# A change to a kernel

A Trainium2 kernel in Tile. Each change is traced through the code before it is run; then its result is given, and at the end why.

## The reference

~~~python
import numpy as np
def setup_inputs():
    batch, heads, seq, dim = 8, 12, 512, 64
    depth = int(np.log2(seq))
    return {
        "Q": np.random.randn(batch, heads, seq, dim).astype(np.float32),
        "K": np.random.randn(batch, heads, seq, dim).astype(np.float32),
        "V": np.random.randn(batch, heads, seq, dim).astype(np.float32),
    }
def reference(Q: np.ndarray, K: np.ndarray, V: np.ndarray) -> np.ndarray:
    batch, heads, seq, dim = Q.shape
    scale = 1.0 / np.sqrt(dim)
    mask = np.zeros((seq, seq))
    for i in range(seq):
        mask[i, i] = 1
        parent = i
        while parent > 0:
            parent = (parent - 1) // 2
            mask[i, parent] = 1
    scores = np.einsum('bhqd,bhkd->bhqk', Q, K) * scale
    scores = scores + (1 - mask) * (-1e9)
    weights = np.exp(scores - np.max(scores, axis=-1, keepdims=True))
    weights = weights / (np.sum(weights, axis=-1, keepdims=True) + 1e-10)
    return np.einsum('bhqk,bhkd->bhqd', weights, V).astype(np.float32)
import numpy as _np_drawn
_drawn = setup_inputs
def setup_inputs():
    _np_drawn.random.seed(105976188)
    return _drawn()
~~~

## The kernel

This version passes the check below.

~~~python
from contextlib import ExitStack
import numpy as np
import ml_dtypes
import concourse.bass as bass
import concourse.tile as tile
from concourse import bass_utils, mybir
from concourse._compat import with_exitstack
CODE = 2048.0
CODE_ROWS = 40
CODE_BITS = 16
NOUT = 10
BEHIND = 64
LANES = 8
COARSE = range(1, 12)
COARSE_K = range(1, 12)
BESIDE = {"K": range(3, 12), "Q": range(3, 12)}
K_BY_POOL = range(6, 12)
UNITS = (
    ("A", 0), ("B", 0), ("L", 3), ("L", 1), ("A", 3), ("B", 3),
    ("T", 0), ("T", 3), ("T", 2), ("T", 1),
    ("A", 2), ("B", 2), ("L", 0), ("L", 2), ("A", 1), ("B", 1),
)
ROWS = {"T": 0, "L": 32, "A": 64, "B": 96}
TOP = 6
TILE2 = (0, 12, 10, 2)
SELF = (2, 3, 2, 3)
ORDER = (2, 0, 3, 1)
PLACE = (1, 3, 0, 2)
def _psum_unit(u):
    return 9 * (u % 2) + u // 2
def _slot_layout(t):
    found = sorted((_psum_unit(u), ROWS[kind]) for u, (kind, s) in enumerate(UNITS) if s == t)
    return [r for _, r in found], [u for u, _ in found]
def _runs_layout(t):
    found = sorted(
        (u % 8 + 9 * (u < 8), ROWS[kind] // 32) for u, (kind, s) in enumerate(UNITS) if s == t
    )
    units, kinds = [p for p, _ in found], [k for _, k in found]
    for first in range(8):
        for x in range(-3, 4):
            for y in range(-3, 4):
                blocks = [first, first + y, first + x, first + x + y]
                if min(blocks) >= 0 and max(blocks) < 8 and [b % 4 for b in blocks] == kinds:
                    return units, (first, x, y)
    raise AssertionError(kinds)
def _nodes(u0):
    return np.concatenate(
        [4 * (ROWS[kind] + np.arange(32)) + t for kind, t in UNITS[u0:u0 + 4]]
    )
def _path(n):
    return [1.0 if c == "1" else -1.0 for c in bin(n + 1)[3:]]
def _mask_codes():
    k1 = np.zeros((64, 128), np.float32)
    q1 = np.zeros((64, 4, 128), np.float32)
    k2 = np.zeros((64, 128), np.float32)
    q2 = np.zeros((64, 4, 128), np.float32)
    for c, node in enumerate(_nodes(TOP)):
        path = _path(node)
        assert len(path) <= 7
        k1[:len(path), c] = np.array(path) * CODE
        k1[7, c] = -len(path) * CODE
    def bits(place):
        return np.array([1.0 if place >> n & 1 else -1.0 for n in range(5)])
    for c in range(128):
        block, place = divmod(c, 32)
        row = 5 * (block // 2)
        k2[row:row + 5, c] = bits(place) * CODE
        k2[10 + block, c] = CODE
    for t in range(4):
        for p in range(128):
            node = 4 * p + t
            path = _path(node)[:7]
            q1[:len(path), PLACE[t], p] = path
            q1[7, PLACE[t], p] = 1.0
            if p < 32:
                continue
            up = [node]
            while up[-1] > 0:
                up.append((up[-1] - 1) // 2)
            q2[10:14, PLACE[t], p] = -7.0
            tile_nodes = _nodes(TILE2[SELF[t] if p < 64 else t])
            found = [divmod(c, 32) for c in range(128) if tile_nodes[c] in up]
            assert len({block // 2 for block, _ in found}) == len(found)
            for block, place in found:
                row = 5 * (block // 2)
                q2[row:row + 5, PLACE[t], p] = bits(place)
                q2[10 + block, PLACE[t], p] = -5.0
    return np.concatenate([k1, q1.reshape(64, -1), k2, q2.reshape(64, -1)], axis=1)
EYE = ((0, 1, 2), (2, 3, 2), (6, -2, -1), (0, 3, 2), (1, 2, 1))
def _eye_twice():
    return np.concatenate([np.eye(128, dtype=np.float32)] * 2, axis=1)
@with_exitstack
def kernel_body(
    ctx: ExitStack,
    tc: tile.TileContext,
    Q: bass.AP,
    K: bass.AP,
    V: bass.AP,
    out: bass.AP,
):
    nc = tc.nc
    B, H, S, D = Q.shape
    P = nc.NUM_PARTITIONS
    assert S == 512 and D == 64 and P == 128 and (B * H) % 4 == 0
    scale = float(1.0 / np.sqrt(D))
    NH = B * H
    NQ = NH // 4
    NP = 2 * NQ
    KB, VB = 8, 16
    GP = KB // 2
    assert NH % VB == 0
    fp32 = mybir.dt.float32
    bf16 = mybir.dt.bfloat16
    AF = mybir.ActivationFunctionType
    ALU = mybir.AluOpType
    Qr = Q.rearrange("b h (p t) d -> p (b h) (t d)", t=4)
    Kr = K.rearrange("b h (p t) d -> p (b h) (t d)", t=4)
    Vr = V.rearrange("b h (p t) d -> p (b h) (t d)", t=4)
    Qc = Q.rearrange("b h (p s) d -> (b h p) (s d)", s=16)
    Kc = K.rearrange("b h (p s) d -> (b h p) (s d)", s=16)
    Or = out.rearrange("b h (p t) d -> p (b h) (t d)", t=4)
    perm_dram = nc.inline_tensor(_eye_twice().astype(ml_dtypes.bfloat16), name="tree_eye")
    code_dram = nc.inline_tensor(
        _mask_codes()[0:CODE_BITS].astype(ml_dtypes.bfloat16), name="tree_codes"
    )
    ctx.enter_context(tc.manual_schedule())
    consts = ctx.enter_context(tc.tile_pool(name="consts", bufs=1))
    loads = ctx.enter_context(tc.tile_pool(name="loads", bufs=3))
    beside = ctx.enter_context(tc.tile_pool(name="beside", bufs=2))
    vloads = ctx.enter_context(tc.tile_pool(name="vloads", bufs=3))
    work = ctx.enter_context(tc.tile_pool(name="work", bufs=2))
    etpool = ctx.enter_context(tc.tile_pool(name="etpool", bufs=3))
    small = ctx.enter_context(tc.tile_pool(name="small", bufs=4))
    opool = ctx.enter_context(tc.tile_pool(name="opool", bufs=NOUT))
    olast = ctx.enter_context(tc.tile_pool(name="olast", bufs=GP))
    psS = ctx.enter_context(tc.tile_pool(name="psS", bufs=1, space=bass.MemoryType.PSUM))
    psT = ctx.enter_context(tc.tile_pool(name="psT", bufs=1, space=bass.MemoryType.PSUM))
    psO = ctx.enter_context(tc.tile_pool(name="psO", bufs=1, space=bass.MemoryType.PSUM))
    ptile = consts.tile([P, 256], bf16)
    codes = consts.tile([P, 1280], bf16)
    qcoarse = consts.tile([P, 2, 4, 4, 32], bf16)
    mixed = consts.tile([P, 2, 4, 8, 4], bf16)
    first = {}
    for name, src in (("K", Kr), ("Q", Qr)):
        first[name] = olast.tile([P, 2, 4, D], fp32, name="ol")
    def first_load(eng, name, src):
        eng.dma_start(
            out=first[name][:, :, :, :].rearrange("p h t d -> p h (t d)"), in_=src[:, 0:2, :]
        )
    first_load(nc.sync, "K", Kr)
    nc.scalar.dma_start(out=ptile[:, :], in_=perm_dram.ap())
    first_load(nc.scalar, "Q", Qr)
    nc.vector.memset(codes[0:64, :], 0.0)
    nc.sync.dma_start(out=codes[0:CODE_BITS, :], in_=code_dram.ap())
    eye = ptile[:, 0:256]
    def eye_blocks(first, x, y, eye=eye):
        return bass.AP(
            eye.tensor, eye.offset + 32 * first,
            [list(eye.ap[0]), [32 * x, 2], [32 * y, 2], [1, 32]],
        )
    runs = [
        (units, eye_blocks(*blocks, mixed[:, :, :, :, :].rearrange("p n k r h -> p (n k r h)")))
        for units, blocks in map(_runs_layout, range(4))
    ]
    qperm, *perms = [eye_blocks(*e) for e in EYE]
    k1code = codes[:, 0:128]
    q1code = codes[:, 128:640]
    k2code = codes[:, 640:768]
    q2code = codes[:, 768:1280]
    idle = consts.tile([P, 512], bf16)
    nc.vector.memset(idle[:, :], 0.0)
    warm = small.tile([P, 1], fp32, name="warm")
    nc.vector.memset(warm[:, :], 0.0)
    nc.scalar.activation(out=warm[:, :], in_=warm[:, :], func=AF.Exp, scale=scale)
    nc.scalar.copy(out=codes[64:64 + CODE_ROWS, :], in_=codes[0:CODE_ROWS, :])
    NV = 2
    NE = 3
    vts, e2s = [], []
    for n in range(NE):
        e2_n = consts.tile([P, 2, 4, 128], bf16, name=f"e2_{n}")
        nc.vector.memset(e2_n[:, :, :, 0:32], 0.0)
        e2s.append(e2_n)
    for n in range(NV):
        vt_n = consts.tile([P, VB, 5, D + 2], bf16, name=f"vt{n}")
        nc.vector.memset(vt_n[:, :, :, D:D + 1], 1.0)
        vts.append(vt_n)
    def head(i, a):
        g, x = divmod(i, GP)
        return KB * g + GP * a + x if g in COARSE else 2 * i + a
    def eye_order():
        for n in range(2):
            src = eye[:, 0:128].rearrange("p (h k r) -> p k r h", h=4, k=4)
            nc.gpsimd.tensor_copy(out=mixed[:, n, :, :, :], in_=src)
    def code_order(rows):
        for n, code in enumerate((q1code, q2code)):
            src = code[rows:rows + CODE_ROWS, :].rearrange("r (t p x) -> r x t p", t=4, x=4)
            nc.gpsimd.tensor_copy(out=qcoarse[rows:rows + CODE_ROWS, n, :, :, :], in_=src)
    qsts, ksts, vsts = {}, {}, {}
    issued = {(name, h) for name in ("kst", "qst") for h in (0, 1)}
    qTs, kTs, kqps, obs, ets, ofs = {}, {}, {}, {}, {}, {}
    def load(kept, pool, name, size, src, h0, n):
        b = h0 // size
        issued.update((name, h) for h in range(h0, h0 + n))
        if b not in kept:
            kept[b] = pool.tile([P, size, 4, D], bf16, name=name)
        return nc.gpsimd.dma_start(
            out=kept[b][:, h0 % size:h0 % size + n, :, :].rearrange("p h t d -> p h (t d)"),
            in_=src[:, h0:h0 + n, :],
        )
    def load_coarse(kept, name, src, h0, n):
        assert n == KB
        issued.update((name, h) for h in range(h0, h0 + n))
        to = kept[h0 // KB] = loads.tile([P, 2, 16, D], bf16, name=name)
        return nc.gpsimd.dma_start(
            out=to[:, :, :, :].rearrange("p g s d -> p g (s d)"),
            in_=src[32 * h0:32 * (h0 + n), :].rearrange("(g r) c -> r g c", g=2),
        )
    def load_k(h0, n):
        if h0 // KB in COARSE_K:
            return load_coarse(ksts, "kst", Kc, h0, n)
        return load(ksts, loads, "kst", KB, Kr, h0, n)
    def load_q(h0, n):
        if h0 // KB in COARSE:
            return load_coarse(qsts, "qst", Qc, h0, n)
        return load(qsts, loads, "qst", KB, Qr, h0, n)
    def load_v(h0, n):
        return load(vsts, vloads, "vst", VB, Vr, h0, n)
    def spread(copy, o, part, h0, h1):
        vt, vst = vts[o % NV][:, :, :, :], vsts[o][:, :, :, :]
        assert all(("vst", VB * o + h) in issued for h in range(h0, h1))
        vt, vst = vt.bitcast(mybir.dt.uint32), vst.bitcast(mybir.dt.uint32)
        w = D // 2
        if part < 4:
            first, slot, step = ((2, 0, 3), (2, 2, -1), (1, 3, -3), (1, 1, 1))[part]
            src = vst[32:64, h0:h1, slot, :]
            src = bass.AP(
                src.tensor, src.offset, [list(src.ap[0]), list(src.ap[1]), [step * w, 2], [1, w]]
            )
            dst = vt[32 * part:32 * part + 32, h0:h1, first:first + 3:2, 0:w]
        elif part < 6:
            r = part - 4
            src = vst[64:128, h0:h1, r:3 + r:2, :]
            dst = vt[64 * r:64 * r + 64, h0:h1, 1 + r:4 + r:2, 0:w]
        else:
            j = part - 6
            src = vst[0:32, h0:h1, UNITS[TOP + j][1], :]
            dst = vt[32 * j:32 * j + 32, h0:h1, 0, 0:w]
        return copy(out=dst, in_=src)
    def spread_top(o, h0=0, h1=VB):
        for part in range(6, 10):
            spread(nc.gpsimd.tensor_copy, o, part, h0, h1)
        for part in ((), (4, 5), (4, 5), (4, 5, 2))[min(o, 3)]:
            spread(nc.gpsimd.tensor_copy, o, part, h0, h1)
    besides = {}
    def lay_beside(copy, name, g):
        kept = (ksts if name == "K" else qsts)[g]
        to = besides[name, g] = beside.tile([P, GP, 4, 2, D], bf16, name=f"{name}beside")
        dst = to[:, :, :, :, :].bitcast(mybir.dt.uint32)
        src = kept[:, :, :, :].bitcast(mybir.dt.uint32)
        if g not in COARSE:
            src = src.rearrange("p (x a) t w -> p x t a w", a=2)
        elif name == "Q" or g in COARSE_K:
            src = src.rearrange("p a s w -> p s a w")
        else:
            src = src.rearrange("p (a x) t w -> p (x t) a w", a=2)
        if g in COARSE:
            dst = dst.rearrange("p x t a w -> p (x t) a w")
        copy(out=dst, in_=src)
    def lay_q(g):
        lay_beside(nc.gpsimd.tensor_copy, "Q", g)
    def lay_early(g):
        lay_beside(nc.gpsimd.tensor_copy, "K", g)
    halves_of, every = [slice(64 * a, 64 * a + 64) for a in range(2)], slice(0, P)
    def turned(name, g, t, both, single):
        if g in BESIDE[name]:
            return [(every, both(besides[name, g]).rearrange("p a d -> p (a d)"))]
        return [(halves_of[a], single(a)) for a in range(2)]
    def transpose_one(dst, rows, units, src, perm):
        step = units[1] - units[0]
        if units[2] - units[1] == step:
            dst = dst[rows, units[0]:units[3] + 1:step, :]
        else:
            gap = units[2] - units[0]
            dst = dst[rows, units[0]:units[0] + 2 * gap, :].rearrange(
                "p (x y) c -> p x y c", x=2
            )[:, :, 0:2, :]
        nc.tensor.transpose(out=dst, in_=src, identity=perm)
    def transpose_keys(i, kqp, half):
        g, x = divmod(i, GP)
        assert all(("kst", head(i, a)) in issued for a in range(2))
        for t in range(4):
            for rows, src in turned(
                "K", g, t, lambda b: b[:, x, t, :, :], lambda a: ksts[g][:, head(i, a) % KB, t, :]
            ):
                transpose_one(kqp[:, half, :, :], rows, _slot_layout(t)[1], src, perms[t])
    def transpose_rows(i, x):
        g = i // GP
        for half in range(2):
            j = 2 * x + half
            for t, (units, perm) in enumerate(runs):
                for rows, src in turned(
                    "K", g, t, lambda b: b[:, j, t, :, :], lambda a: ksts[g][:, a, 4 * j + t, :]
                ):
                    dst = kqps[i][rows, half, units[0], :]
                    dst = bass.AP(
                        dst.tensor, dst.offset,
                        [list(dst.ap[0])] + [[32 * (u - units[0]), 2] for u in units[2:0:-1]] + [[1, 32]],
                    )
                    nc.tensor.transpose(out=dst, in_=src, identity=perm)
    def transpose_coarse(i):
        g, x = divmod(i, GP)
        kqps[i] = kqps[i - 1] if x == 3 else psT.tile([P, 2, 32, 32], bf16, name="kqp")
        if x < 2 and g in COARSE_K:
            assert all(("kst", h) in issued for h in range(KB * g, KB * g + KB))
            return transpose_rows(i, x)
        if x < 2:
            for half in range(2):
                transpose_keys(GP * g + 2 * x + half, kqps[i], half)
            return
        assert all(("qst", h) in issued for h in range(KB * g, KB * g + KB))
        for half in range(2):
            for y, t in enumerate(ORDER):
                four = 2 * x - 4 + half
                for rows, src in turned(
                    "Q", g, t, lambda b: b[:, four, t, :, :], lambda a: qsts[g][:, a, 4 * four + t, :]
                ):
                    u = 16 * half + y
                    dst = kqps[i][rows, x - 2, u:u + 13:4, :]
                    nc.tensor.transpose(out=dst, in_=src, identity=eye[:, 0:128])
    def transpose(i, halves=(0, 1)):
        g = i // GP
        if g in COARSE:
            return transpose_coarse(i)
        if 0 in halves:
            kqps[i] = psT.tile([P, 2, 32, 32], bf16, name="kqp")
            transpose_keys(i, kqps[i], 0)
        assert all(("qst", h) in issued for h in (2 * i, 2 * i + 1))
        for y, t in enumerate(ORDER if 1 in halves else ()):
            for rows, src in turned(
                "Q", g, t, lambda b: b[:, i % GP, t, :, :], lambda a: qsts[g][:, 2 * i % KB + a, t, :]
            ):
                units = [2 * y, 2 * y + 1, 2 * y + 9, 2 * y + 10]
                transpose_one(kqps[i][:, 1, :, :], rows, units, src, qperm)
    kqgs = {}
    def key_columns(i):
        whole = kqgs[i // GP][:, 0, :, :, :].rearrange("p x u c -> p (x u c)")
        return whole.rearrange("p (n j) -> p n j", j=16)
    def evac(i):
        g, x = divmod(i, GP)
        if x == 0 and g in COARSE_K:
            kqgs[g] = work.tile([P, 2, GP, 16, 32], bf16, name="kq")
        elif x == 0:
            kqgs[g] = work.tile([P, GP, 2, 16, 32], bf16, name="kq")
        if g in COARSE_K:
            dst = kqgs[g][:, 1, 2 * (x % 2):2 * (x % 2) + 2, :, :]
        elif g in COARSE:
            dst = kqgs[g][:, 2 * (x % 2):2 * (x % 2) + 2, x // 2, :, :]
        else:
            dst = kqgs[g][:, x, :, :, :]
        if g in COARSE and x >= 2:
            dst = kqgs[g][:, 1, :, :, :].rearrange("p k u c -> p (k u c)")
            src = kqps[i][:, :, :, :].rearrange("p k u c -> p (k u c)")
            return nc.vector.tensor_copy(out=dst, in_=src) if x == 3 else None
        if g in COARSE_K:
            src = kqps[i][:, :, 9, :]
            src = bass.AP(
                src.tensor, src.offset,
                [list(src.ap[0]), [-9 * 32, 2], [4, 64], [1024, 2], [1, 4]],
            )
            dst = key_columns(i)[:, :, 8 * x:8 * x + 8].rearrange("p (g n) (j h) -> p g n j h", g=2, j=2)
            return nc.vector.tensor_copy(out=dst, in_=src)
        src = kqps[i][:, :, 0:18, :]
        src = bass.AP(
            src.tensor, src.offset,
            [list(src.ap[0]), [1024, 2], [32, 8], [9 * 32, 2], [1, 32]],
        )
        nc.vector.tensor_copy(
            out=dst.rearrange("p k (x y) c -> p k x y c", y=2), in_=src
        )
    def keys(i, a, u):
        g, x = divmod(i, GP)
        if g in COARSE_K:
            whole = kqgs[g][64 * a:64 * a + 64, 0, :, :, :].rearrange("p x u c -> p (x u c)")
            return whole[:, 128 * u + x:128 * (u + 4):GP]
        return kqgs[g][64 * a:64 * a + 64, x, 0, u:u + 4, :].rearrange("p u c -> p (u c)")
    def columns(g, whole, lo, hi):
        whole = whole.rearrange("p (x c) -> p x c", x=4)
        if g in COARSE:
            return whole[:, :, lo // 4:hi // 4]
        return whole.rearrange("p x c -> p (x c)")[:, lo:hi]
    def queries(i, a, lo, hi):
        g, x = divmod(i, GP)
        rows = slice(64 * a, 64 * a + 64)
        if g in COARSE:
            every_four = kqgs[g][rows, 1, :, :, :] if g in COARSE_K else kqgs[g][rows, :, 1, :, :]
            return every_four[:, :, 4 * x:4 * x + 4, :].rearrange("p x t c -> p x (t c)")[
                :, :, lo // 4:hi // 4
            ]
        return kqgs[g][rows, x, 1, :, :].rearrange("p u c -> p (u c)")[:, lo:hi]
    def query_codes(i, a, n, lo, hi):
        g = i // GP
        rows = slice(64 * a, 64 * a + CODE_ROWS)
        if g in COARSE:
            whole = qcoarse[rows, n, :, :, :].rearrange("p x t c -> p (x t c)")
        else:
            whole = (q1code, q2code)[n][rows, :]
        return columns(g, whole, lo, hi)
    def scores1(i):
        g = i // GP
        sp = psS.tile([P, 2, 512], fp32, name="s1")
        for a in range(2):
            nc.tensor.matmul(
                out=columns(g, sp[:, a, :], 0, 512), lhsT=k1code[64 * a:64 * a + CODE_ROWS, :],
                rhs=query_codes(i, a, 0, 0, 512), start=True, stop=False,
            )
        for a in range(2):
            nc.tensor.matmul(
                out=columns(g, sp[:, a, :], 0, 512), lhsT=keys(i, a, TOP),
                rhs=queries(i, a, 0, 512), start=False, stop=True,
            )
        et = etpool.tile([P, 2, 4, 128], bf16, name="e1")
        if g in COARSE:
            dst = et[:, :, :, :].rearrange("p a t (c x) -> p a (t c) x", x=4)
            src = sp[:, :, :].rearrange("p a (x c) -> p a c x", x=4)
        else:
            dst = et[:, :, :, :].rearrange("p a t c -> p (a t c)")
            src = sp[:, :, :].rearrange("p a c -> p (a c)")
        nc.scalar.activation(out=dst, in_=src, func=AF.Exp, scale=scale)
        ets[i] = et
    def scores2(i):
        g = i // GP
        sp = psS.tile([P, 2, 4, 128], fp32, name="s2")
        flat = sp[:, :, :, :].rearrange("p a t c -> p a (t c)")
        for a in range(2):
            nc.tensor.matmul(
                out=columns(g, flat[:, a, :], 32, 512), lhsT=k2code[64 * a:64 * a + CODE_ROWS, :],
                rhs=query_codes(i, a, 1, 32, 512), start=True, stop=False,
            )
        for t, lo, hi in ((2, 32, 192), (0, 192, 256), (3, 288, 448), (1, 448, 512)):
            for a in range(2):
                nc.tensor.matmul(
                    out=columns(g, flat[:, a, :], lo, hi), lhsT=keys(i, a, TILE2[t]),
                    rhs=queries(i, a, lo, hi), start=False, stop=t == 1,
                )
        dst, src = e2s[i % NE][:, :, :, 32:128], sp[:, :, :, 32:128]
        if g in COARSE:
            src = sp[:, :, :, :].rearrange("p a x (t c) -> p a t c x", t=4)[:, :, :, 8:32, :]
            pieces = [
                (dst[:, a, :, :].rearrange("p t (c x) -> p t c x", x=4), src[:, a, :, :, :])
                for a in range(2)
            ]
        else:
            pieces = [
                (dst.rearrange("p a t c -> p (a t) c"), src.rearrange("p a t c -> p (a t) c"))
            ]
        for dst, src in pieces:
            nc.scalar.activation(out=dst, in_=src, func=AF.Exp, scale=scale)
    def values(i):
        if i < NP - 1:
            obs[i] = ob = psO.tile([P, 2, 512], fp32, name="ob")
        else:
            obs[i] = ob = psS.tile([P, 2, 512], fp32, name="s1")
        e1, e2, vt = ets[i], e2s[i % NE], vts[(2 * i // VB) % NV]
        def product(e, a, t, tile_v, lo=0, hi=128, **flags):
            nc.tensor.matmul(
                out=ob[lo:hi, a, 65 * t:65 * t + 65],
                lhsT=e[:, a, PLACE[t], lo:hi],
                rhs=vt[:, head(i, a) % VB, tile_v, 0:D + 1],
                **flags,
            )
        def halves(a):
            for t in (0, 1):
                product(e2, a, t, 1 + SELF[t], 0, 64, start=False, stop=t == 1)
                product(e2, a, t, 1 + t, 64, 128, start=False, stop=t == 1)
        for a in range(2):
            for t in range(4):
                product(e1, a, t, 0, start=t == 0, stop=False)
            for t in (2, 3):
                product(e2, a, t, 1 + t, start=False, stop=False)
            if i == NP - 1:
                halves(a)
        if i < NP - 1:
            for a in range(2):
                halves(a)
    def norm(i):
        g = i // GP
        if i >= NP - GP:
            ofs[i] = olast.tile([P, 2, 4, D], fp32, name="ol")
        elif i % GP == 0:
            ofs[g] = opool.tile([P, KB, 4, D], fp32, name="of")
        o4 = obs[i][:, :, 0:260].rearrange("p a (t c) -> p a t c", c=D + 1)
        rec = small.tile([P, 2, 4, 1], fp32, name="rec")
        first, last = head(i, 0) % KB, head(i, 1) % KB
        for a, n in ((0, 2),) if i < NP - 1 else ((0, 1), (1, 1)):
            nc.vector.reciprocal(out=rec[:, a:a + n, :, :], in_=o4[:, a:a + n, :, D:D + 1])
            if i >= NP - GP:
                dst = ofs[i][:, a:a + n, :, :]
            elif n == 2:
                dst = ofs[g][:, first:last + 1:last - first, :, :]
            nc.vector.tensor_tensor(
                out=dst,
                in0=o4[:, a:a + n, :, 0:D],
                in1=rec[:, a:a + n, :, :].to_broadcast([P, n, 4, D]),
                op=ALU.mult,
            )
    def store(eng, g):
        return eng.dma_start(
            out=Or[:, KB * g:KB * g + KB, :],
            in_=ofs[g][:, :, :, :].rearrange("p h t d -> p h (t d)"),
        )
    def store_pair(eng, i, a=0, n=2):
        h0, h1 = head(i, 0), head(i, 1)
        heads = slice(h0, h1 + 1, h1 - h0) if n == 2 else slice(head(i, a), head(i, a) + 1)
        return eng.dma_start(
            out=Or[:, heads, :],
            in_=ofs[i][:, a:a + n, :, :].rearrange("p h t d -> p h (t d)"),
        )
    def pool_program():
        K_BEFORE = {
            6: (load_k, 8 * KB, KB), 10: (spread_top, 5, 0, KB), 11: (store, nc.gpsimd, 5),
        }
        Q_BEFORE = {
            3: (load_k, 5 * KB, KB), 4: (load_k, 6 * KB, KB), 5: (spread_top, 3, 0, KB), 6: (spread_top, 3, KB, VB),
            9: (spread_top, 4, KB, VB), 10: (spread_top, 5, KB, VB),
        }
        ops = [
            (load_k, 2, 2), (load_q, 2, 2), (load_v, 0, 8), (load_k, 4, 4),
            (load_q, 4, 2), (load_q, 6, 2), (load_k, 8, 8), (load_q, 8, 8), (eye_order,),
            (load_v, 8, 8), (code_order, 0), (code_order, 64),
            (load_k, 16, 8), (load_q, 16, 8), (load_v, 16, 8),
            (load_k, 24, 8), (load_q, 24, 8), (load_v, 24, 8),
            (load_k, 32, 8), (spread_top, 0, KB, VB), (spread_top, 1, 0, KB),
            (load_v, 32, 8), (load_q, 32, 8), (load_k, 40, 8),
            (spread_top, 1, KB, VB),
        ]
        stored = 0
        for h in range(40, NH, KB):
            if h == 40:
                ops += [(load_v, h, KB), (load_q, h, KB)]
            else:
                ops += [(load_k, h, KB), (load_q, h, KB)]
            if h + KB < NH:
                ops.append((load_v, h + KB, KB))
            if h % VB == KB:
                ops.append((spread_top, h // VB, 0, KB))
            elif h >= 48:
                ops.append((spread_top, h // VB - 1, KB, VB))
            while KB * stored + KB + BEHIND <= h + KB:
                ops.append((store, nc.gpsimd, stored))
                stored += 1
        ops.append((spread_top, NH // VB - 1, KB, VB))
        ops += [(store, nc.gpsimd, q) for q in range(stored, NH // KB - 1)]
        ops += [(store_pair, nc.gpsimd, i) for i in (NP - 4, NP - 3)]
        for g in BESIDE["Q"]:
            if g in Q_BEFORE:
                ops.insert(ops.index(Q_BEFORE[g]), (lay_q, g))
                continue
            at = ops.index((load_q, KB * g, KB)) + 1
            behind = 0
            while behind < LANES:
                behind += {load_k: 1, load_q: 1, load_v: 1, store: 2, store_pair: 1}.get(ops[at][0], 0)
                at += 1
            ops.insert(at, (lay_q, g))
        for g in K_BY_POOL:
            before = K_BEFORE.get(g, (lay_q, g))
            ops.insert(ops.index(before), (lay_early, g))
        return ops
    def ready(op, i):
        f, args = op[0], op[1:]
        if f in (load_k, load_q):
            g = args[0] // KB - 3
            name = "K" if f is load_k else "Q"
            return (name, g) in besides if g in BESIDE[name] else done >= GP * (g + 1)
        if f in (code_order, eye_order):
            return True
        if f in (lay_q, lay_early):
            return done >= GP * (args[0] - 1)
        if f is load_v:
            return 2 * i >= args[0] + args[1] - 3 * VB
        if f is spread_top:
            return 2 * i >= VB * (args[0] + 1 - NV)
        if f is store_pair:
            return i > args[1]
        return i >= GP * (args[1] + 1)
    BY_VECTOR = {
        0: [(0, 0, 0, 8), (0, 7, 0, 8), (0, 2, 0, 8), (0, 6, 0, 8), (0, 9, 0, 4), (0, 3, 0, 8), (0, 8, 4, 8)],
        1: [(0, 4, 4, 8)],
        2: [(0, 1, 4, 8)],
        3: [(0, 4, 8, 16), (0, 5, 8, 16)],
        4: [(0, 3, 8, 16), (0, 0, 8, 16)],
        7: [(1, 1, 0, 8), (1, 3, 0, 8)],
        8: [(1, 0, 0, 8)],
        11: [(1, 1, 8, 16), (1, 3, 8, 16)],
        12: [(1, 0, 8, 16)],
        13: [(2, 2, 0, 8)],
        14: [(2, 3, 0, 8)],
        15: [(2, 0, 0, 8)],
        17: [(2, 2, 8, 16)],
        18: [(2, 3, 8, 16)],
        19: [(2, 0, 8, 16)],
    }
    BY_SCALAR = {
        0: [(0, 8, 0, 4), (0, 1, 0, 4), (0, 4, 0, 4), (0, 5, 0, 8)],
        2: [(0, 9, 4, 8)],
        4: [(0, 1, 8, 16), (0, 2, 8, 16)],
        8: [(1, 2, 0, 8)],
        12: [(1, 2, 8, 16)],
        15: [(2, 1, 0, 8)],
        18: [(2, 1, 8, 16)],
    }
    STEADY_VECTOR = {0: 0, 1: 1, 3: 3}
    STEADY_SCALAR = {}
    def spread_by(copy, table, steady, i):
        todo = list(table.get(i, []))
        for lead, h0 in ((4, 0), (0, 8)):
            o, j = divmod(i + lead, 8)
            if o >= 3 and o < NH // VB and j in steady:
                todo.append((o, steady[j], h0, h0 + 8))
        for args in todo:
            spread(copy, *args)
    program = pool_program()
    def pool(i):
        while program and ready(program[0], i):
            op = program.pop(0)
            op[0](*op[1:])
    def spin(name, n):
        pool, shape = (psS, [P, 2, 512]) if name == "s1" else (psO, [P, 2, 512])
        tile = pool.tile(shape, fp32, name=name)
        for _ in range(n):
            nc.tensor.matmul(
                out=tile[:, 0, :], lhsT=idle[:, 0:128], rhs=idle[:, :], start=True, stop=True
            )
    def lay_k(i):
        for g in BESIDE["K"]:
            if g not in K_BY_POOL and i == K_TURN.get(g, GP * g - 7):
                lay_beside(nc.vector.tensor_copy, "K", g)
    spin("s1", 9)
    for kept, name, src in ((ksts, "kst", "K"), (qsts, "qst", "Q")):
        kept[0] = loads.tile([P, KB, 4, D], bf16, name=name)
        nc.vector.tensor_copy(out=kept[0][:, 0:2, :, :], in_=first[src][:, :, :, :])
    TWICE = (9,)
    K_TURN = {3: 7, 4: 10, 5: 14}
    FIRST = ['XKSQ', 'SXXXKXQDVAT', 'SVATT', 'SVTT', 'STV', 'STVD']
    done = 1
    pool(-1)
    transpose(0)
    evac(0)
    valued = False
    for i in range(NP + 1):
        steps = FIRST[i] if i < len(FIRST) else "STVT" if i in TWICE else "SVT" if i == 8 else "STV"
        for n, step in enumerate(steps):
            if step == "S" and i < NP:
                scores1(i)
                scores2(i)
            if step == "V" and i >= 1:
                values(i - 1)
                norm(i - 1)
                valued = True
            if step == "T" and done < NP:
                transpose(done)
                evac(done)
                done += 1
                if "T" not in steps[n + 1:]:
                    lay_k(i)
            if step == "K":
                transpose(done, (0,))
            if step == "Q":
                transpose(done, (1,))
                evac(done)
                done += 1
            if step == "X":
                spin("s1" if valued else "ob", 2)
            if step == "D":
                spread_by(nc.vector.tensor_copy, BY_VECTOR, STEADY_VECTOR, i)
            if step == "A":
                spread_by(nc.scalar.copy, BY_SCALAR, STEADY_SCALAR, i)
        if "D" not in steps:
            spread_by(nc.vector.tensor_copy, BY_VECTOR, STEADY_VECTOR, i)
        if "A" not in steps:
            spread_by(nc.scalar.copy, BY_SCALAR, STEADY_SCALAR, i)
        if "T" not in steps:
            lay_k(i)
        pool(i)
        if i == NP - 1:
            store_pair(nc.sync, NP - 2)
    assert not program
    store_pair(nc.sync, NP - 1, 0, 1)
    store_pair(nc.scalar, NP - 1, 1, 1)
_INS = ['Q', 'K', 'V']
_OUTS = [((8, 12, 512, 64), 'float32')]
def kernel(**inputs):
    import numpy as _np
    import concourse.bacc as _bacc
    import concourse.tile as _tile
    from concourse import mybir as _mybir
    from concourse.bass_utils import run_bass_kernel_spmd as _run
    nc = _bacc.Bacc("TRN2", target_bir_lowering=False, num_devices=1)
    arrays, args = {}, []
    for name in _INS:
        a = _np.ascontiguousarray(inputs[name])
        if a.dtype.kind in "iu":
            a = a.astype(_np.int64)
        arrays[f"in_{name}_dram"] = a
        args.append(nc.dram_tensor(f"in_{name}_dram", a.shape, _mybir.dt.from_np(a.dtype), kind="ExternalInput").ap())
    for i, (shape, dtype) in enumerate(_OUTS):
        dt = _mybir.dt.from_np(_np.dtype(dtype))
        args.append(nc.dram_tensor(f"out_{i}_dram", shape, dt, kind="ExternalOutput").ap())
    with _tile.TileContext(nc) as tc:
        kernel_body(tc, *args)
    r = _run(nc, [arrays], core_ids=[0])
    got = tuple(r.results[0][f"out_{i}_dram"] for i in range(len(_OUTS)))
    return got[0]
~~~

## The check

Each version is built for the chip and then run in the instruction-level simulator with its race detector on. The run must end, and the outputs must be finite and agree with the reference within bounds. A version can fail by a data race, a semaphore race, a deadlock, NaN or inf, wrong values, a read of memory that it has not written, or a refusal by the build. The simulator fills memory that was never written with NaN and refuses most reads of bytes that still belong to an earlier tile. Tile gives a tile its slot at its first write; tiles of one tag take their slots in the order in which the code first writes them, while other ready work may be reordered; a deadlock over slots is found when the kernel is built.

## Change 1, to the kernel above

~~~diff
--- before.py
+++ after.py
@@ -630,57 +630,55 @@
             nc.tensor.matmul(
                 out=tile[:, 0, :], lhsT=idle[:, 0:128], rhs=idle[:, :], start=True, stop=True
             )
-    def lay_k(i):
-        for g in BESIDE["K"]:
-            if g not in K_BY_POOL and i == K_TURN.get(g, GP * g - 7):
-                lay_beside(nc.vector.tensor_copy, "K", g)
     spin("s1", 9)
     for kept, name, src in ((ksts, "kst", "K"), (qsts, "qst", "Q")):
         kept[0] = loads.tile([P, KB, 4, D], bf16, name=name)
         nc.vector.tensor_copy(out=kept[0][:, 0:2, :, :], in_=first[src][:, :, :, :])
-    TWICE = (9,)
-    K_TURN = {3: 7, 4: 10, 5: 14}
-    FIRST = ['XKSQ', 'SXXXKXQDVAT', 'SVATT', 'SVTT', 'STV', 'STVD']
-    done = 1
+    EARLY = "X K S Q D0 A0 S X6 K X Q D1 V A1 T S V A2 T T D2 S V T T D3 A3 S T V D4 A4 S T V D5"
+    TURNS = {7: 'S T L3 V', 8: 'S V T', 9: 'S T V T', 10: 'S T L4 V', 14: 'S T L5 V'}
+    done, scored, valued = 1, 0, 0
     pool(-1)
     transpose(0)
     evac(0)
-    valued = False
-    for i in range(NP + 1):
-        steps = FIRST[i] if i < len(FIRST) else "STVT" if i in TWICE else "SVT" if i == 8 else "STV"
-        for n, step in enumerate(steps):
-            if step == "S" and i < NP:
-                scores1(i)
-                scores2(i)
-            if step == "V" and i >= 1:
-                values(i - 1)
-                norm(i - 1)
-                valued = True
-            if step == "T" and done < NP:
-                transpose(done)
-                evac(done)
-                done += 1
-                if "T" not in steps[n + 1:]:
-                    lay_k(i)
-            if step == "K":
-                transpose(done, (0,))
-            if step == "Q":
-                transpose(done, (1,))
-                evac(done)
-                done += 1
-            if step == "X":
-                spin("s1" if valued else "ob", 2)
-            if step == "D":
-                spread_by(nc.vector.tensor_copy, BY_VECTOR, STEADY_VECTOR, i)
-            if step == "A":
-                spread_by(nc.scalar.copy, BY_SCALAR, STEADY_SCALAR, i)
-        if "D" not in steps:
-            spread_by(nc.vector.tensor_copy, BY_VECTOR, STEADY_VECTOR, i)
-        if "A" not in steps:
-            spread_by(nc.scalar.copy, BY_SCALAR, STEADY_SCALAR, i)
-        if "T" not in steps:
-            lay_k(i)
-        pool(i)
+    def step(token):
+        nonlocal done, scored, valued
+        kind, n = token[0], token[1:]
+        if kind == "S" and scored < NP:
+            scores1(scored)
+            scores2(scored)
+            scored += 1
+        if kind == "V" and valued < NP:
+            values(valued)
+            norm(valued)
+            valued += 1
+        if kind in "TK" and done < NP:
+            transpose(done, (0, 1) if kind == "T" else (0,))
+        if kind == "Q":
+            transpose(done, (1,))
+        if kind in "TQ" and done < NP:
+            evac(done)
+            done += 1
+        if kind == "X":
+            spin("s1" if valued else "ob", int(n or 2))
+        if kind == "D":
+            for args in BY_VECTOR.get(int(n), []):
+                spread(nc.vector.tensor_copy, *args)
+        if kind == "A":
+            for args in BY_SCALAR.get(int(n), []):
+                spread(nc.scalar.copy, *args)
+        if kind == "L":
+            lay_beside(nc.vector.tensor_copy, "K", int(n))
+    for token in EARLY.split():
+        step(token)
+        if token[0] in "STVQ":
+            pool(valued)
+    for i in range(scored, NP + 1):
+        turn = "S T V" if i not in TURNS else TURNS[i]
+        for token in turn.split():
+            step(token)
+        spread_by(nc.vector.tensor_copy, BY_VECTOR, STEADY_VECTOR, i)
+        spread_by(nc.scalar.copy, BY_SCALAR, STEADY_SCALAR, i)
+        pool(valued)
         if i == NP - 1:
             store_pair(nc.sync, NP - 2)
     assert not program
~~~

### Trace

1. The diff, in order.
 - `lay_k`, `TWICE`, `K_TURN` and `FIRST` go. `EARLY` and `TURNS` replace them.
 - `done` is joined by the counters `scored` and `valued`. `valued` was a bool and is now a count.
 - `step(token)` replaces the loop body. It touches tags `s1`, `s2`, `ob`, `kqp`, `e1` and `Kbeside` through the old helpers.
 - `XXX` (three `spin` tiles of 2 matmuls) becomes `X6` (one `ob` tile of 6).
 - Trips 0 to 5 come from `EARLY`, with `pool(valued)` after every S, T, V and Q. Trips from 6 on run a turn, then the spreads, then `pool(valued)`.

2. Python scope. `step` declares `nonlocal done, scored, valued`, all bound in `kernel_body` before `pool(-1)`. `ready` reads the same `done` cell. No remaining line names `lay_k`, `K_TURN`, `TWICE` or `FIRST`. `int(n or 2)` gives 2 for "X" and 6 for "X6"; D, A and L tokens all carry digits. Nothing breaks here.

3. Does `EARLY` replay trips 0 to 5?
 - Trip 0: old `XKSQ`, then D, A. New `X K S Q D0 A0`.
 - Trip 1: old `SXXXKXQDVAT`. New `S X6 K X Q D1 V A1 T`. `BY_SCALAR` has no key 1, so A1 is empty.
 - Trip 2: old `SVATT`, then D. New `S V A2 T T D2`.
 - Trip 3: old `SVTT`, then D, A. New `S V T T D3 A3`.
 - Trip 4: `S T V D4 A4`. Trip 5: `S T V D5`, with no table entries.
 - The steady spreads need `o >= 3`, so `i + 4 >= 24` at the earliest. Dropping `spread_by` below trip 6 loses nothing.
 After `EARLY`, `scored` is 6, `valued` is 5 and `done` is 10 (values after each trip: 2, 4, 6, 8, 9, 10). The old loop reached the same counts after trip 5.

4. The later turns.
 - `range(6, 49)`. Trip 7 is `S T L3 V`: the old `STV` called `lay_k(7)` right after T, laying g = 3. Trip 8 is `S V T` and trip 9 is `S T V T`, as before.
 - Trips 10 and 14 lay g = 4 and 5 after T. Groups 6 to 11 belong to `K_BY_POOL`. No other `lay_k` fired.
 - A middle trip, 20: S scores 20, T, then V does values(19); `valued` = 20, so `pool(valued)` is `pool(20)`.
 - Trip 47: values(46), norm(46), then the sync `store_pair(NP - 2)` on pair 46. Trip 48: S is skipped at `scored` = 48, V does 47, and `pool(48)` runs. The sequence is the old one.

5. Are key layouts still ahead of their readers? L3 comes at trip 7, where T leaves `done` at 12. transpose(12) runs on trip 8, so `besides["K", 3]` exists first. L4 on trip 10 follows T at `done` = 16, before transpose(16) on trip 11. L5 on trip 14 follows T at `done` = 20, before transpose(20). The tag `Kbeside` has two slots in `beside`: L5 takes the one of g = 3, whose readers end by pair 15, so they precede it in code. `lay_early(6)` is ready at `done >= 20`, and `pool` on trip 14 runs after L5, so the tag's write order stays 3, 4, 5, 6. Closed.

6. The extra `pool` calls are the real alteration: Pool work may now be emitted earlier in code. Can a load take a slot before its old tile's last reader is written?
 - `pool(-1)`: runs through `load_v(16)`, then blocks at `load_k(24)`, whose group is 3 - 3 = 0 and which needs `done >= 4`.
 - After S and Q of trips 0 and 1, `done` is 1, 2, 2, 3: still blocked. After V of trip 1 it is 3; after T it is 4 and `load_k(24)` and `load_q(24)` go. transposes 0 to 3 are all in code by then, so `kst0` and `qst0` have no later reader. `pool` is never called after K, so no half-done pair is counted.
 - `load_v(24)` goes into the existing tile of o = 1.
 - `load_k(32)` needs `done >= 8`: reached by the second T of trip 3, with transposes 4 to 7 emitted. Before that, `done` 5, 6, 7 stays blocked.

7. A sharper case: `load_v(48)` opens `vst` o = 3 over o = 0 and is ready when `2 * i >= 48 + 8 - 48`, that is i >= 4. On trip 4 `pool(4)` now runs after V but before D4 and A4, which still read `vsts[0]` at heads 8 to 16. Does the program get there? The list order is `load_v(32)`, `load_q(32)`, then `lay_q(3)` inserted before `load_k(40)`, and `load_v(48)` comes later. `load_k(40)` is group 5 - 3 = 2, not in `BESIDE["K"]`, so it needs `done >= 12`. That is trip 7, after all of `EARLY`, where D4 and A4 are long in code. The gate holds `load_v(48)` back.

8. What does leave early after trip 3's last T: `load_k(32)`, `spread_top(0, 8, 16)`, `spread_top(1, 0, 8)`, `load_v(32)`, `load_q(32)`, `lay_q(3)`. They now precede D3 and A3 in code.
 - `spread_top(0, 8, 16)` writes parts 6 to 9, slot 0 of `vt0`; D3 writes parts 4 and 5, in slots 1 to 4. The bytes are disjoint.
 - `spread_top(1, ...)` writes `vt1`, unread before group 2's values, and reads `vst1`, whose loads are issued.
 - `load_v(32)` takes the third, unused `vst` slot.
 - `load_q(32)` replaces `qst1`, whose reads end with transpose 7, already emitted at `done` = 8.
 - `lay_q(3)` reads `qst3`, loaded on trip 1. Tile orders these accesses.

9. Value spreads against their readers. D0 and A0 fill heads 0 to 8 in part; D1 (part 4, heads 4 to 8), A2 (part 9) and D2 (part 1) come before values(2) on trip 3. Pair 4 reads heads 8 and 12 at V of trip 5, after D3, D4, A4 and the `spread_top(0, 8, 16)` of trip 3. No unwritten bytes are read.

10. `X6`. One `ob` tile, `tile[:, 0, :]` of 512 fp32, is one 2 KiB bank; six matmuls each use `start=True`. The Trainium skill's PSUM page says `first_mm` clears the bank's bits and overwrites, and matmul writes land in issue order. The plain `X` and values(0) then take the single `ob` slot, each after an earlier tile with no outstanding reader. `valued` is 0 at every X, so the name is always `ob`. Harmless.

11. End gates: `store` needs `i >= 4 * (q + 1)`, and q = 10 is ready at 44; pair 45 needs `i > 45`. `valued` reaches 48, so `assert not program` holds.

12. Forecast: a pass. The riskiest new access is the early `pool(4)` ahead of D4 and A4, where a `vst` slot could change hands; `load_k(40)` waiting on `done >= 12` closes it. Every other move keeps the old order or touches disjoint bytes.

Verdict before the run: it passes the check (chance of passing: 95 in 100).

### Result

The version passed the check.

## Why change 1 passed

A near version read memory that it had not written, or went out of bounds:

~~~text
RuntimeError: Attempt to read data for sbuf tensor vt0_116 (id: 17) accessed memory that's partially uninitialized
~~~

From that version to this one:

~~~diff
--- before.py
+++ after.py
@@ -635,5 +635,5 @@
         kept[0] = loads.tile([P, KB, 4, D], bf16, name=name)
         nc.vector.tensor_copy(out=kept[0][:, 0:2, :, :], in_=first[src][:, :, :, :])
-    EARLY = "X K S Q S X6 K X Q D0 V A0 T D1 A1 S V A2 T T D2 S V T T D3 A3 S T V D4 A4 S T V D5"
+    EARLY = "X K S Q D0 A0 S X6 K X Q D1 V A1 T S V A2 T T D2 S V T T D3 A3 S T V D4 A4 S T V D5"
     TURNS = {7: 'S T L3 V', 8: 'S V T', 9: 'S T V T', 10: 'S T L4 V', 14: 'S T L5 V'}
     done, scored, valued = 1, 0, 0
~~~

The change replaces a fixed per-trip order by the token string `EARLY`, so the easiest thing to break is a spread that must precede the `V` that reads it. The first `V` runs values(0), whose matmuls take `vt[:, head(i, a) % VB, tile_v, 0:D + 1]` over all 128 partitions for heads 0 and 1. `vt0` begins with only its ones column set by a memset. `BY_VECTOR[0]` writes parts 0, 7, 2, 6, 9 and 3 for those heads. `BY_SCALAR[0]` writes the remaining parts 8, 1, 4 and 5. Both tables must therefore be emitted before the first `V`; the code decides this.

In this version `D0 A0` stands right after the first `Q`, well ahead of the first `V`, as in the passing kernel, where both followed trip 0.

The near version puts `D0` before `V` but `A0` after it, so values(0) is written ahead of the copies for those four parts. Its message names `vt0_116` as partially uninitialized, which fits: part of the tile was filled by D0, the rest not. The reading matmul is not named; likely it belongs to values(0). The later place of `D0` there was harmless, since it still came before `V`.

On a chip. No chip run of this version is shown, and a pass in the simulator leaves that open.

The trace in hindsight. The outcome was right. Step 3 decided it, by laying the tokens of `EARLY` beside the old trips and finding the same order. Step 9 handled the value spreads, but wrote only "D0 and A0 fill heads 0 to 8 in part" and did not set `A0` against the first `V`, the one order the near version breaks. Step 12 named `pool(4)` ahead of D4 and A4 as the riskiest access; `load_k(40)` waiting for `done >= 12` does hold that. Recounted, the counts of `done` 2, 4, 6, 8, 9, 10 and the gates in steps 6, 7 and 11 agree with the code. Step 6 gives a wrong reason in "`pool` is never called after K": in `X K S Q` the `S` after the first `K` does call `pool`, with pair 1 half transposed. No half-done pair is counted because `done` rises only at `Q` or `T`. The pass settles the early Pool work of step 8 for the simulator only.

To carry over. When a hand-written token order replaces fixed trips, check for each first reader of a tile's heads and parts that every table filling them, on every engine, is emitted before it: here both `D0` and `A0` before the first `V`.
